# Two-layer adaptive-norm decoder with forgetting and differential attention and squared-ReLU MLP

A Trainium2 kernel in Tile, and a series of changes to it. Each change is traced through the code, then its result is given.

Each weight block of the projections passes through `block`, which loads it by DMA and splits it into a rounded `F32R` high part and a remainder, so that three partial products per tile recover most of the fp32 product. `block` also drives background work: attention tasks from `run_tasks`, the modulation generators `ada_T` and `ada_G` in `side`, and deferred pieces in `later`. Activations are kept transposed in `hT`, attention outputs and MLP hidden tiles share tag `hm`, and PSUM is divided into four `mm` and four `bank` slots. `settle` runs the `finish` functions that turn accumulated modulation sums into `modT` columns and gate rows. Tile derives the semaphores from the order in which the code reads and writes each tile, and it hands a slot on when all accesses to the earlier tile are done.

## The inputs

The reference program's inputs, by name, type and shape:

~~~text
x: float32 [1, 256, 2048]
c: float32 [1, 2048]
positions: int32 [1, 256]
w_ada: float32 [2, 2048, 12288]
b_ada: float32 [2, 12288]
w_in: float32 [2, 2048, 6152]
b_f: float32 [2, 8]
lambda_q1: float32 [2, 64]
lambda_k1: float32 [2, 64]
lambda_q2: float32 [2, 64]
lambda_k2: float32 [2, 64]
subln_g: float32 [2, 128]
w_o: float32 [2, 2048, 2048]
ln1_g: float32 [2, 2048]
ln1_b: float32 [2, 2048]
w_up: float32 [2, 2048, 8192]
w_down: float32 [2, 8192, 2048]
ln2_g: float32 [2, 2048]
ln2_b: float32 [2, 2048]
~~~

## The kernel

This version passes the check below.

~~~python
import math
from contextlib import ExitStack
import numpy as np
import concourse.bass as bass
import concourse.tile as tile
from concourse import mybir
from concourse.masks import make_identity
from concourse._compat import with_exitstack
F32 = mybir.dt.float32
F32R = mybir.dt.float32r
I32 = mybir.dt.int32
AF = mybir.ActivationFunctionType
ALU = mybir.AluOpType
PSUM = bass.MemoryType.PSUM
P = 128
D = 2048
S = 256
NT = S // P
KT = D // P
DEPTH = 2
HD = 128
NF = 8
ND = 8
FW = NF * HD
DFF = 4 * D
GRP = 2048
ROT = 16
HALF = ROT // 2
THETA = 500000.0
ALPHA = (2.0 * DEPTH) ** 0.25
LN_EPS = 1e-5
RMS_EPS = 1e-5
BIG = 1e30
CW = 512
OFF_FQ, OFF_FK, OFF_FV = 0, FW, 2 * FW
OFF_FF = 3 * FW
OFF_DQ = OFF_FF + NF
OFF_DK = OFF_DQ + FW
OFF_DV = OFF_DK + FW
RAW_BUFS = 7
W_BUFS = 3
G_BUFS = 10
E1_BUFS = 8
E2_BUFS = 5
PASSES = [(0, 4), (4, 8), (8, 12), (12, 16)]
SKIP = 2
AHEAD = 10
TAIL = (8, 12)
OTAIL = 8
HOLDS = {(0, 3): 6, (1, 0): 12, (1, 3): 12}
LEAD = 8
WAIT = ((50, 0), (40, 40))
GAP = 2
PREP = 3
FSTART = 3
STEP = ((2, 2), (2, 2))
RATES = ((0.8, 0.8, 1.0, 0.6, 1.2), (1.1, 0.53, 0.64, 0.25))
def lambda_init(layer):
    return 0.8 - 0.6 * math.exp(-0.3 * layer)
def short(v, bits):
    m, e = math.frexp(v)
    return math.ldexp(float(round(m * 2**bits)), e - bits)
@with_exitstack
def decoder(ctx: ExitStack, tc: tile.TileContext, x, c, positions, w_ada, b_ada, w_in, b_f,
            lambda_q1, lambda_k1, lambda_q2, lambda_k2, subln_g, w_o, ln1_g, ln1_b, w_up, w_down,
            ln2_g, ln2_b, out):
    nc = tc.nc
    const = ctx.enter_context(tc.tile_pool(name="const", bufs=1))
    big = ctx.enter_context(tc.tile_pool(name="big", bufs=1))
    wp = ctx.enter_context(tc.tile_pool(name="wp", bufs=1))
    gp = ctx.enter_context(tc.tile_pool(name="gp", bufs=1))
    sm = ctx.enter_context(tc.tile_pool(name="sm", bufs=2))
    psum = ctx.enter_context(tc.tile_pool(name="psum", bufs=4, space=PSUM))
    def bank():
        return psum.tile([P, 512], F32, tag="bank", name="bank", bufs=4)
    def mm():
        return psum.tile([P, 512], F32, tag="mm", name="mm", bufs=4)
    def g4(shape, name, dtype=F32):
        return gp.tile(shape, dtype, tag="g4", name=name, bufs=G_BUFS)
    def e1(shape, name, dtype=F32):
        return sm.tile(shape, dtype, tag="e1", name=name, bufs=E1_BUFS)
    def e2(shape, name):
        return sm.tile(shape, F32, tag="e2", name=name, bufs=E2_BUFS)
    crow = e1([KT, P], "crow")
    nc.sync.dma_start(crow, c.rearrange("b (a p) -> (b a) p", p=P))
    ident = const.tile([P, P], F32, name="ident")
    make_identity(nc, ident)
    pc = bank()
    nc.tensor.transpose(pc[:, 0:KT], crow, ident[0:KT, 0:KT])
    cact = const.tile([P, KT], F32, name="cact")
    nc.scalar.activation(cact, pc[:, 0:KT], AF.Silu)
    xacc = big.tile([P, NT, D], F32, name="xacc")
    ones = const.tile([P, P], F32, name="ones")
    nc.vector.memset(ones, 1.0)
    ones_r = const.tile([P, P], F32R, name="ones_r")
    nc.vector.tensor_copy(ones_r, ones)
    badaT = []
    def bias_T(l):
        r1 = e1([96, P], "r1")
        nc.sync.dma_start(r1, b_ada[l].rearrange("(a p) -> a p", p=P))
        pv = bank()
        nc.tensor.transpose(pv[:, 0:96], r1, ident[0:96, 0:96])
        bT = const.tile([P, 96], F32, name=f"badaT{l}")
        nc.vector.tensor_copy(bT, pv[:, 0:96])
        badaT.append(bT)
    def split_w(raw, a, b, into=None):
        if into is None:
            wh = wp.tile([P, a, b], F32R, tag="wh", name="wh", bufs=W_BUFS)
            wl = wp.tile([P, a, b], F32R, tag="wl", name="wl", bufs=W_BUFS)
        else:
            wh, wl = into
        nc.scalar.copy(wh, raw)
        nc.vector.tensor_sub(wl, raw, wh.bitcast(F32))
        return wh, wl
    def wload(src, a, b, into=None):
        raw = wp.tile([P, a, b], F32, tag="raw", name="raw", bufs=RAW_BUFS)
        nc.sync.dma_start(raw, src)
        return split_w(raw, a, b, into)
    def ada_add(acc, raw, kt, fresh):
        k = cact[:, kt:kt + 1]
        if fresh:
            nc.vector.tensor_scalar(acc, raw, k, None, ALU.mult)
        else:
            nc.vector.scalar_tensor_tensor(acc, raw, k, acc, ALU.mult, ALU.add)
    def ada_T(l, vec, kt0):
        acc = gp.tile([P, 2, CW], F32, tag="acc", name="acc", bufs=1)
        for kt in range(KT):
            raw = wp.tile([P, 2, CW], F32, tag="raw", name="rawa", bufs=RAW_BUFS)
            rows = w_ada[l, kt * P:(kt + 1) * P, :].rearrange("p (v n) -> p v n", n=D)
            nc.sync.dma_start(raw, rows[:, vec:vec + 2, kt0 * P:kt0 * P + CW])
            ada_add(acc, raw, kt, kt == 0)
            if kt < KT - 1:
                yield 1
        def finish():
            ps = bank()
            for f in range(8):
                nc.tensor.matmul(ps[:, f:f + 1], lhsT=acc[:, f // 4, (f % 4) * P:(f % 4 + 1) * P],
                                 rhs=ones[:, 0:1], start=True, stop=True)
            for i in range(2):
                s0 = (vec + i) * KT + kt0
                nc.vector.scalar_tensor_tensor(modT[l, vec + i][:, kt0:kt0 + 4], ps[:, 4 * i:4 * i + 4], float(i),
                                               badaT[l][:, s0:s0 + 4], ALU.add, ALU.add)
        pending[(l, vec, kt0)] = finish
        yield 1
    def ada_G(l, vec):
        gates[l, vec] = []
        for half in range(2):
            c0 = vec * D + half * 1024
            acc = gp.tile([P, 1024], F32, tag="acc", name="acc", bufs=1)
            nc.gpsimd.memset(acc, 0.0)
            nc.sync.dma_start(acc[0:1, :], b_ada[l:l + 1, c0:c0 + 1024])
            for kt in range(KT):
                raw = wp.tile([P, 1024], F32, tag="raw", name="rawa", bufs=RAW_BUFS)
                nc.sync.dma_start(raw, w_ada[l, kt * P:(kt + 1) * P, c0:c0 + 1024])
                ada_add(acc, raw, kt, False)
                if kt < KT - 1:
                    yield 1
            hi, lo = split_w(acc.unsqueeze(1), 1, 1024)
            g = g4([P, 1024], f"gate{l}_{vec}_{half}")
            gates[l, vec].append(g)
            def finish(g=g, hi=hi, lo=lo):
                for q in range(2):
                    qs = slice(q * CW, (q + 1) * CW)
                    ps = bank()
                    nc.tensor.matmul(ps, lhsT=ones_r, rhs=hi[:, 0, qs], start=True, stop=False)
                    nc.tensor.matmul(ps, lhsT=ones_r, rhs=lo[:, 0, qs], start=False, stop=True)
                    nc.scalar.activation(g[:, qs], ps, AF.Identity, bias=ones[:, 0:1])
            pending[(l, vec, "gate", half)] = finish
            yield 1
    modT = {}
    gates = {}
    ready = set()
    pending = {}
    side = []
    rate = [0.0, 0.0]
    later = []
    hold = [0]
    nop = lambda: None
    def want_mod(l, vec, kts=range(0, KT, 4)):
        for v in (vec, vec + 1):
            if (l, v) not in modT:
                modT[l, v] = const.tile([P, KT], F32, name=f"mod{l}_{v}")
        return [ada_T(l, vec, kt0) for kt0 in kts]
    def side_rate(per_block):
        rate[0] = per_block
    def settle(*keys):
        for k in keys or list(pending):
            if k in pending:
                pending.pop(k)()
                ready.add(k)
    def side_pop():
        settle()
        try:
            return next(side[0])
        except StopIteration:
            side.pop(0)
            return 0
    def side_step():
        rate[1] += rate[0]
        while rate[1] >= 1.0 and side:
            rate[1] -= side_pop()
        if not side:
            rate[1] = 0.0
    def side_flush():
        while side:
            side_pop()
        settle()
    def gate_part(key, half):
        side_until(key + ("gate", half))
        return gates[key][half]
    def side_until(*keys):
        while True:
            settle(*keys)
            if all(k in ready for k in keys):
                break
            side_pop()
    tasks = []
    count = [0]
    def spawn(gen, after=0):
        tasks.append([count[0] + after, gen])
    def run_tasks(now=None):
        for t in list(tasks):
            if t[0] <= count[0] or now:
                try:
                    t[0] = count[0] + next(t[1])
                except StopIteration:
                    tasks.remove(t)
    def finish_tasks():
        while tasks:
            run_tasks(True)
    def block(src, a, b, into=None, quiet=False):
        count[0] += 1
        run_tasks()
        settle()
        if hold[0] > 0:
            hold[0] -= 1
        elif not quiet:
            side_step()
        if later:
            later.pop(0)()
        return wload(src, a, b, into)
    def mm3(o, hi, lo, wh, wl, start, stop):
        nc.tensor.matmul(o, lhsT=hi, rhs=wh, start=start, stop=False)
        nc.tensor.matmul(o, lhsT=hi, rhs=wl, start=False, stop=False)
        nc.tensor.matmul(o, lhsT=lo, rhs=wh, start=False, stop=stop)
    def proj(po, lhs, wrows, c0, kt0, kt1, first=True, last=True):
        for kb in range(kt0, kt1, 2):
            wh, wl = block(wrows(kb, 2, c0, CW), 2, CW)
            need_h(kb + AHEAD)
            for j in range(2):
                kt = kb + j
                for t in range(NT):
                    mm3(po[t], lhs(kt, 0, t), lhs(kt, 1, t), wh[:, j, :], wl[:, j, :],
                        first and kt == kt0, last and kt == kt1 - 1)
    def proj_T(po, hT, wrows, c0, kt0, kt1, first=True, last=True):
        for kb in range(kt0, kt1, 2):
            wh, wl = block(wrows(kb, 2, c0, CW), 2, CW)
            need_h(kb + AHEAD)
            for j in range(2):
                kt = kb + j
                for f in range(4):
                    cs = slice(f * P, (f + 1) * P)
                    o = po[f // 2][:, (f % 2) * S:(f % 2 + 1) * S]
                    nc.tensor.matmul(o, lhsT=wh[:, j, cs], rhs=hT[:, kt, 0, :],
                                     start=first and kt == kt0 and f % 2 == 0, stop=False)
                    nc.tensor.matmul(o, lhsT=wh[:, j, cs], rhs=hT[:, kt, 1, :], start=False, stop=False)
                    nc.tensor.matmul(o, lhsT=wl[:, j, cs], rhs=hT[:, kt, 0, :], start=False,
                                     stop=last and kt == kt1 - 1 and f % 2 == 1)
    def proj_tail(po, lhs, wrows, c0, kt0, kt1, done):
        room = big.tile([P, 4, 2, 2, CW], F32R, tag="hT", name="room")
        ws = []
        for i, kb in enumerate(range(kt0, kt1, 2)):
            ws.append(block(wrows(kb, 2, c0, CW), 2, CW, (room[:, i, 0], room[:, i, 1]) if i < 4 else None))
        for t in range(NT):
            for kt in range(kt0, kt1):
                wh, wl = ws[(kt - kt0) // 2]
                j = (kt - kt0) % 2
                mm3(po[t], lhs(kt, 0, t), lhs(kt, 1, t), wh[:, j, :], wl[:, j, :], False, kt == kt1 - 1)
            done(t)
    def rows_of(w):
        def f(kb, a, c0, n):
            return w[kb * P:(kb + a) * P, c0:c0 + n].rearrange("(a p) n -> p a n", p=P)
        return f
    mask = const.tile([P, 2, P], F32, name="mask")
    tri = const.tile([P, 2, P], F32, name="tri")
    sel = const.tile([P, NF], F32, name="sel")
    FL = const.tile([P, S], F32R, name="FL")
    FG = const.tile([P, S], F32, name="FG")
    rowc = const.tile([4 * NF, 5], F32, name="rowc")
    mhalf = const.tile([P, 2], F32, name="mhalf")
    sinT = const.tile([P, NT, HALF], F32, name="sinT")
    cosT = const.tile([P, NT, HALF], F32, name="cosT")
    neglam = const.tile([P, DEPTH], F32, name="neglam")
    subg = const.tile([P, DEPTH], F32, name="subg")
    bfb = const.tile([P, DEPTH, NF], F32, name="bfb")
    lnT = const.tile([P, 4, DEPTH, KT], F32, name="lnT")
    def constants():
        nc.gpsimd.memset(mhalf, -0.5)
        nc.gpsimd.memset(mask, 0.0)
        nc.gpsimd.affine_select(out=mask[:, 1, :], in_=mask[:, 1, :], compare_op=ALU.is_ge, fill=BIG,
                                base=0, pattern=[[-1, P]], channel_multiplier=1)
        nc.gpsimd.memset(tri, 1.0)
        nc.gpsimd.affine_select(out=tri[:, 0, :], in_=tri[:, 0, :], compare_op=ALU.is_ge, fill=0.0,
                                base=0, pattern=[[1, P]], channel_multiplier=-1)
        nc.gpsimd.memset(sel, 0.0)
        nc.gpsimd.memset(FL.bitcast(F32), 0.0)
        nc.gpsimd.memset(FG, 0.0)
        for i in range(4):
            nc.gpsimd.affine_select(out=sel, in_=sel, compare_op=ALU.not_equal, fill=1.0, base=-NF * i,
                                    pattern=[[-1, NF]], channel_multiplier=1)
        nc.gpsimd.memset(rowc, 1.0)
        for i in range(4):
            for base, sign in ((-NF * i, 1), (NF * (i + 1) - 1, -1)):
                nc.gpsimd.affine_select(out=rowc[:, i:i + 1], in_=rowc[:, i:i + 1], compare_op=ALU.is_ge,
                                        fill=0.0, base=base, pattern=[[0, 1]], channel_multiplier=sign)
        nc.gpsimd.affine_select(out=rowc[:, 4:5], in_=rowc[:, 4:5], compare_op=ALU.is_ge, fill=0.0,
                                base=-2 * NF, pattern=[[0, 1]], channel_multiplier=1)
        pos_i = const.tile([P, NT], I32, name="pos_i")
        nc.sync.dma_start(pos_i, positions[0].rearrange("(t p) -> p t", p=P))
        yield
        bias_T(0)
        yield
        pos_f = const.tile([P, NT], F32, name="pos_f")
        nc.vector.tensor_copy(pos_f, pos_i)
        inv_freq = np.float32(THETA) ** (-np.arange(0, ROT, 2, dtype=np.float32) / np.float32(ROT))
        shp = [P, NT, HALF]
        ang = const.tile(shp, F32, name="ang")
        for i in range(HALF):
            nc.vector.tensor_scalar(ang[:, :, i], pos_f, float(inv_freq[i]), None, ALU.mult)
        RND = 1.5 * 2.0**23
        turn = const.tile(shp, F32, name="turn")
        nc.vector.tensor_scalar(turn, ang, 1.0 / (2 * math.pi), None, ALU.mult)
        nc.vector.tensor_scalar(turn, turn, RND, None, ALU.add)
        nc.vector.tensor_scalar(turn, turn, -RND, None, ALU.add)
        th = const.tile(shp, F32, name="th")
        nc.vector.tensor_scalar(th, turn, RND * 2.0**11, None, ALU.add)
        nc.vector.tensor_scalar(th, th, -RND * 2.0**11, None, ALU.add)
        tl = const.tile(shp, F32, name="tl")
        nc.vector.tensor_sub(tl, turn, th)
        c1 = short(2 * math.pi, 11)
        c2 = short(2 * math.pi - c1, 11)
        c3 = 2 * math.pi - c1 - c2
        for part, coef in ((th, c1), (tl, c1), (th, c2), (tl, c2), (turn, c3)):
            nc.vector.scalar_tensor_tensor(ang, part, -coef, ang, ALU.mult, ALU.add)
        PI_IN = 3.1415925
        nc.vector.tensor_scalar(ang, ang, PI_IN, -PI_IN, ALU.min, ALU.max)
        nc.scalar.activation(sinT, ang, AF.Sin)
        nc.scalar.activation(cosT, ang, AF.Sin, scale=0.5)
        nc.vector.tensor_mul(cosT, cosT, cosT)
        nc.vector.tensor_scalar(cosT, cosT, -2.0, 1.0, ALU.mult, ALU.add)
        r2 = e1([P, P], "r2")
        for i, v in enumerate((ln1_g, ln1_b, ln2_g, ln2_b)):
            nc.sync.dma_start(r2[i * 32:(i + 1) * 32], v.rearrange("l (a p) -> (l a) p", p=P))
            yield
        pv = bank()
        nc.tensor.transpose(pv[:, 0:P], r2, ident)
        nc.vector.tensor_copy(lnT, pv[:, 0:P].rearrange("p (v l a) -> p v l a", v=4, l=DEPTH))
        nc.sync.dma_start(bfb, b_f.rearrange("(o l) n -> o l n", o=1).broadcast_to([P, DEPTH, NF]))
        yield
        nc.sync.dma_start(subg, subln_g.rearrange("l p -> p l"))
        yield
        dots = const.tile([P, 2, DEPTH], F32, name="dots")
        for i, (a, b) in enumerate(((lambda_q1, lambda_k1), (lambda_q2, lambda_k2))):
            ta = e1([P, DEPTH, 64], "ta")
            tb = e1([P, DEPTH, 64], "tb")
            for dst, v in ((ta, a), (tb, b)):
                nc.sync.dma_start(dst, v.rearrange("(o l) n -> o l n", o=1).broadcast_to([P, DEPTH, 64]))
                yield
            nc.vector.tensor_mul(ta, ta, tb)
            nc.vector.reduce_sum(dots[:, i, :], ta, axis=mybir.AxisListType.X)
        ex = const.tile([P, 2, DEPTH], F32, name="ex")
        nc.scalar.activation(ex, dots, AF.Exp)
        nc.vector.tensor_sub(neglam, ex[:, 1, :], ex[:, 0, :])
        for l in range(DEPTH):
            nc.vector.tensor_scalar(neglam[:, l:l + 1], neglam[:, l:l + 1], -lambda_init(l), None, ALU.add)
            nc.vector.tensor_scalar(subg[:, l:l + 1], subg[:, l:l + 1], 1.0 - lambda_init(l), None, ALU.mult)
        bias_T(1)
    h_steps = [None, KT, KT]
    def need_h(upto):
        while h_steps[1] < min(upto, h_steps[2]):
            h_steps[1] = next(h_steps[0])
    turned = {}
    def turn(k2):
        pt = bank().rearrange("p (a s) -> p a s", a=2)
        for j in range(2):
            for t in range(NT):
                nc.tensor.transpose(pt[:, j, t * P:(t + 1) * P],
                                    xacc[:, t, (k2 + j) * P:(k2 + j + 1) * P], ident)
        return pt
    def make_h(hT, A, B, kt0, kt1, coef=None):
        for k2 in range(kt0, kt1, 2):
            if coef is not None and k2 % 4 == 0:
                coef(k2)
            pt = turned.pop(k2) if k2 in turned else turn(k2)
            h32 = e2([P, 2, S], "h32")
            for j in range(2):
                kt = k2 + j
                nc.scalar.activation(h32[:, j, :], pt[:, j, :], AF.Identity,
                                     bias=B[:, kt:kt + 1], scale=A[:, kt:kt + 1])
            nc.vector.tensor_copy(hT[:, k2:k2 + 2, 0, :], h32)
            nc.vector.tensor_sub(hT[:, k2:k2 + 2, 1, :], h32, hT[:, k2:k2 + 2, 0, :].bitcast(F32))
            yield k2 + 2
    def add_gated(po, key, ch, stats, last, tiles=range(NT)):
        g = gate_part(key, ch // 2)[:, (ch % 2) * CW:(ch % 2 + 1) * CW]
        cs = slice(ch * CW, (ch + 1) * CW)
        for t in tiles:
            tmp = e2([P, CW], "tmp")
            nc.vector.tensor_mul(tmp, po[t], g)
            nc.vector.tensor_add(xacc[:, t, cs], xacc[:, t, cs], tmp)
            if last:
                nc.vector.bn_stats(stats[:, t, ch, :], xacc[:, t, cs])
    def row_stats(stats, t):
        mv = sm.tile([P, 2], F32, tag="mv", name="mv")
        nc.vector.bn_aggr(mv, stats[:, t])
        ve = sm.tile([P, 1], F32, tag="ve", name="ve")
        nc.vector.tensor_scalar(ve, mv[:, 1:2], LN_EPS, None, ALU.add)
        rs = sm.tile([P, 1], F32, tag="rs", name="rs")
        nc.gpsimd.tensor_tensor(rs, ve, mhalf[:, 0:1], ALU.pow)
        return mv[:, 0:1], rs
    def normalize(t, q, mean, rs):
        xs = xacc[:, t, q * CW:(q + 1) * CW]
        nc.vector.tensor_scalar(xs, xs, mean, rs, ALU.subtract, ALU.mult)
    def norm_first(stats):
        ms = row_stats(stats, 0)
        for q in range(4):
            normalize(0, q, *ms)
    def norm_h(stats, A, B, coef, key, end=KT):
        ms = [None] + [row_stats(stats, t) for t in range(1, NT)]
        hT = big.tile([P, KT, 2, S], F32R, tag="hT", name="hT")
        def steps():
            for q in range(4):
                for t in range(1, NT):
                    normalize(t, q, *ms[t])
                yield from make_h(hT, A, B, q * 4, q * 4 + 4, coef)
        h_steps[:] = [steps(), 0, end]
        hold[0] = HOLDS[key]
        need_h(AHEAD)
        return hT
    def affine_later(g, b):
        def piece(ch):
            cs = slice(ch * CW, (ch + 1) * CW)
            gb = e2([P, CW], "gb")
            nc.sync.dma_start(gb, g[:, cs].broadcast_to([P, CW]))
            bb = e2([P, CW], "bb")
            nc.sync.dma_start(bb, b[:, cs].broadcast_to([P, CW]))
            for t in range(NT):
                xs = xacc[:, t, cs]
                nc.vector.scalar_tensor_tensor(xs, xs, ALPHA, gb, ALU.mult, ALU.mult)
                nc.vector.scalar_tensor_tensor(xs, bb, ALPHA, xs, ALU.mult, ALU.add)
        pieces = [lambda ch=ch: piece(ch) for ch in range(4)]
        return pieces
    def do_later(pieces, wait=4, every=2):
        later.extend([nop] * wait)
        for p in pieces:
            later.extend([p] + [nop] * every)
    def final_rows():
        res = []
        for ch in range(4):
            cs = slice(ch * CW, (ch + 1) * CW)
            gb = g4([P, 2, CW], "gbf")
            nc.sync.dma_start(gb[:, 0, :], ln2_g[DEPTH - 1:DEPTH, cs].broadcast_to([P, CW]))
            nc.sync.dma_start(gb[:, 1, :], ln2_b[DEPTH - 1:DEPTH, cs].broadcast_to([P, CW]))
            res.append(gb)
        return res
    def final(stats, t, gbs):
        mean, rs = row_stats(stats, t)
        for ch in range(4):
            cs = slice(ch * CW, (ch + 1) * CW)
            xs = xacc[:, t, cs]
            nc.vector.scalar_tensor_tensor(xs, xs, mean, gbs[ch][:, 0, :], ALU.subtract, ALU.mult)
            nc.vector.scalar_tensor_tensor(xs, xs, rs, gbs[ch][:, 1, :], ALU.mult, ALU.add)
            nc.sync.dma_start(out[0, t * P:(t + 1) * P, cs], xs)
    def split_out(dst, kt, src):
        nc.scalar.copy(dst[:, kt, 0, :], src)
        nc.vector.tensor_sub(dst[:, kt, 1, :], src, dst[:, kt, 0, :].bitcast(F32))
    def heads_T(raw, name):
        oT = g4([P, 4, S], name)
        for h2 in range(0, 4, 2):
            pt = bank().rearrange("p (a s) -> p a s", a=2)
            for j in range(2):
                for t in range(NT):
                    nc.tensor.transpose(pt[:, j, t * P:(t + 1) * P],
                                        raw[:, t, (h2 + j) * HD:(h2 + j + 1) * HD], ident)
            nc.scalar.copy(oT[:, h2:h2 + 2, :], pt)
        return oT
    def softmax_rows(ps, qt):
        nk = (qt + 1) * P
        m = mask[:, 1, :] if qt == 0 else mask.rearrange("p a k -> p (a k)")
        s = e1([P, S], "s")[:, 0:nk]
        mn = sm.tile([P, 1], F32, tag="mn", name="mn", bufs=4)
        nc.vector.tensor_tensor_reduce(s, ps, m, 1.0, 3.0e38, ALU.add, ALU.min, mn)
        su = sm.tile([P, 1], F32, tag="su", name="su", bufs=4)
        nc.scalar.activation(s, s, AF.Exp, bias=mn, scale=-1.0, accum_out=su)
        rs = sm.tile([P, 1], F32, tag="rs4", name="rs", bufs=4)
        nc.vector.reciprocal(rs, su)
        return s, rs
    def probs_T(p0, p1):
        pt = bank()
        nc.tensor.transpose(pt[:, 0:P], p0, ident)
        nc.tensor.transpose(pt[:, P:2 * P], p1[:, 0:P], ident)
        nc.tensor.transpose(pt[:, 2 * P:3 * P], p1[:, P:2 * P], ident)
        pT = sm.tile([P, 3 * P], F32, tag="pT", name="pT", bufs=2)
        nc.scalar.copy(pT, pt[:, 0:3 * P])
        return pT
    def fox_head(h, qT, kT, V, FR, MX):
        j = h % 4
        ps = bank().rearrange("p (a s) -> p a s", a=2)
        pr = []
        for qt in range(NT):
            nk = (qt + 1) * P
            nc.tensor.matmul(ps[:, qt, 0:nk], lhsT=qT[:, j, qt * P:(qt + 1) * P], rhs=kT[:, j, 0:nk],
                             start=qt == 0, stop=False)
        for qt in range(NT):
            nk = (qt + 1) * P
            nc.tensor.matmul(ps[:, qt, 0:nk], lhsT=FL[:, qt * P:(qt + 1) * P], rhs=FR[:, j, 0:nk],
                             start=False, stop=qt == NT - 1)
        for qt in range(NT):
            p, rs = softmax_rows(ps[:, qt, 0:(qt + 1) * P], qt)
            nc.scalar.mul(p, p, rs)
            pr.append(p)
        yield GAP
        pT = probs_T(*pr)
        yield GAP
        po = bank()
        v = V[h // 4][:, :, (h % 4) * HD:(h % 4 + 1) * HD]
        nc.tensor.matmul(po[:, 0:S], lhsT=v[:, 0, :], rhs=pT[:, 0:S], start=True, stop=False)
        nc.tensor.matmul(po[:, P:S], lhsT=v[:, 1, :], rhs=pT[:, S:S + P], start=False, stop=True)
        split_out(MX, h, po[:, 0:S])
    def diff_head(l, h, qT, kT, V, MX):
        j = h % 4
        pss = [bank().rearrange("p (a s) -> p a s", a=2) for _ in range(2)]
        for qt in range(NT):
            nk = (qt + 1) * P
            for cc in range(2):
                rr = slice(cc * 64, cc * 64 + 64)
                nc.tensor.matmul(pss[cc][:, qt, 0:nk], lhsT=qT[rr, j, qt * P:(qt + 1) * P],
                                 rhs=kT[rr, j, 0:nk], start=True, stop=True)
        pr = []
        for qt in range(NT):
            nk = (qt + 1) * P
            p1, r1 = softmax_rows(pss[1][:, qt, 0:nk], qt)
            nc.vector.tensor_mul(r1, r1, neglam[:, l:l + 1])
            nc.scalar.mul(p1, p1, r1)
            p0, r0 = softmax_rows(pss[0][:, qt, 0:nk], qt)
            nc.vector.scalar_tensor_tensor(p0, p0, r0, p1, ALU.mult, ALU.add)
            pr.append(p0)
        yield GAP
        pT = probs_T(*pr)
        yield GAP
        po = bank()
        v = V[h // 4][:, :, (h % 4) * HD:(h % 4 + 1) * HD]
        nc.tensor.matmul(po[:, 0:P], lhsT=pT[:, 0:P], rhs=v[:, 0, :], start=True, stop=True)
        nc.tensor.matmul(po[:, P:S], lhsT=pT[:, P:S], rhs=v[:, 0, :], start=True, stop=False)
        nc.tensor.matmul(po[:, P:S], lhsT=pT[:, S:S + P], rhs=v[:, 1, :], start=False, stop=True)
        ms = sm.tile([P, NT], F32, tag="ms", name="ms")
        o = e1([P, NT, HD], "o")
        for qt in range(NT):
            nc.scalar.activation(o[:, qt, :], po[:, qt * P:(qt + 1) * P], AF.Square, accum_out=ms[:, qt:qt + 1])
        nc.vector.tensor_scalar(ms, ms, 1.0 / HD, RMS_EPS, ALU.mult, ALU.add)
        ri = sm.tile([P, NT], F32, tag="ri", name="ri")
        nc.gpsimd.tensor_tensor(ri, ms, mhalf, ALU.pow)
        for qt in range(NT):
            nc.scalar.mul(o[:, qt, :], po[:, qt * P:(qt + 1) * P], ri[:, qt:qt + 1])
        yield GAP
        pt = bank()
        for qt in range(NT):
            nc.tensor.transpose(pt[:, qt * P:(qt + 1) * P], o[:, qt, :], ident)
        nc.scalar.mul(MX[:, h, 0, :], pt[:, 0:S], subg[:, l:l + 1])
        nc.vector.scalar_tensor_tensor(MX[:, h, 1, :], pt[:, 0:S], subg[:, l:l + 1], MX[:, h, 0, :].bitcast(F32),
                                       ALU.mult, ALU.subtract)
    def rope(raw):
        v = raw.rearrange("p t (c d) -> p t c d", d=64)
        x1, x2 = v[:, :, :, 0:HALF], v[:, :, :, HALF:ROT]
        cb = cosT.unsqueeze(2).broadcast_to([P, NT, 8, HALF])
        sb = sinT.unsqueeze(2).broadcast_to([P, NT, 8, HALF])
        t = [e1([P, NT, 8, HALF], f"rope{i}") for i in range(4)]
        nc.vector.tensor_mul(t[0], x1, cb)
        nc.vector.tensor_mul(t[1], x2, sb)
        nc.vector.tensor_mul(t[2], x2, cb)
        nc.vector.tensor_mul(t[3], x1, sb)
        nc.vector.tensor_sub(x1, t[0], t[1])
        nc.vector.tensor_add(x2, t[2], t[3])
    def forget(l, hT):
        raw = wp.tile([P, KT, NF], F32, tag="raw", name="fraw", bufs=RAW_BUFS)
        nc.sync.dma_start(raw, w_in[l, :, OFF_FF:OFF_FF + NF].rearrange("(a p) n -> p a n", p=P))
        wf = wp.tile([P, KT, 2 * NF], F32R, tag="wh", name="wf", bufs=W_BUFS)
        nc.scalar.copy(wf[:, :, 0:NF], raw)
        nc.vector.tensor_sub(wf[:, :, NF:2 * NF], raw, wf[:, :, 0:NF].bitcast(F32))
        pw = bank()
        for kt in range(KT):
            nc.tensor.matmul(pw[0:2 * NF], lhsT=wf[:, kt, :], rhs=hT[:, kt].rearrange("p a s -> p (a s)"),
                             start=kt == 0, stop=kt == KT - 1)
        zr = e2([2 * NF, 2, S], "zr")
        nc.scalar.copy(zr, pw[0:2 * NF].rearrange("p (a s) -> p a s", a=2))
        yield 1
        pf = bank()
        for t in range(NT):
            for a in range(2):
                nc.tensor.matmul(pf[:, t * NF:(t + 1) * NF], lhsT=zr[:, a, t * P:(t + 1) * P],
                                 rhs=sel[0:2 * NF, :], start=a == 0, stop=a == 1)
        shp = [P, NT, NF]
        z = sm.tile(shp, F32, tag="fz", name="z", bufs=1)
        nc.vector.tensor_add(z, pf[:, 0:NT * NF].rearrange("p (t n) -> p t n", t=NT),
                             bfb[:, l, :].unsqueeze(1).broadcast_to(shp))
        e = sm.tile(shp, F32, tag="fe", name="e", bufs=1)
        u = sm.tile(shp, F32, tag="fu", name="u", bufs=1)
        nc.vector.scalar_tensor_tensor(e, z, -1.0, z, ALU.mult, ALU.min)
        nc.scalar.activation(e, e, AF.Exp)
        nc.vector.tensor_scalar(u, e, 1.0, None, ALU.add)
        lf = sm.tile([P, NT, 4, NF], F32, tag="fl", name="lf", bufs=1)
        nc.scalar.activation(lf[:, :, 0, :], u, AF.Ln)
        nc.vector.tensor_scalar(u, u, -1.0, None, ALU.add)
        nc.vector.tensor_sub(e, e, u)
        nc.vector.tensor_add(e, e, lf[:, :, 0, :])
        nc.vector.tensor_scalar(z, z, 0.0, None, ALU.min)
        for i in range(4):
            nc.vector.tensor_sub(lf[:, :, i, :], z, e)
        R = 4 * NF
        yield 2
        pcum = bank()
        nc.tensor.matmul(pcum[0:R, 0:S], lhsT=lf[:, 0].rearrange("p a n -> p (a n)"),
                         rhs=tri.rearrange("p a k -> p (a k)"), start=True, stop=False)
        nc.tensor.matmul(pcum[0:R, P:S], lhsT=lf[:, 1].rearrange("p a n -> p (a n)"),
                         rhs=tri[:, 0, :], start=False, stop=True)
        fh = e1([R, S], "fh", F32R)
        nc.scalar.copy(fh, pcum[0:R, 0:S])
        fl = e1([R, S], "fl")
        nc.vector.tensor_sub(fl, pcum[0:R, 0:S], fh.bitcast(F32))
        tA = e1([R, S], "tA")
        nc.vector.tensor_scalar(tA, fh.bitcast(F32), rowc[:, 0:1], -1.0, ALU.mult, ALU.mult)
        tB = e1([R, S], "tB")
        nc.vector.tensor_scalar(tB, fl, rowc[:, 1:2], rowc[:, 4:5], ALU.mult, ALU.subtract)
        nc.vector.tensor_sub(FL[0:R], tA, tB)
        nc.vector.tensor_scalar(tA, fh.bitcast(F32), rowc[:, 2:3], rowc[:, 0:1], ALU.mult, ALU.add)
        nc.vector.tensor_scalar(tB, fl, rowc[:, 3:4], rowc[:, 1:2], ALU.mult, ALU.add)
        nc.vector.tensor_add(FG[0:R], tA, tB)
    def mixer(l, hT, gate_key, stats, passes, done):
        wr = rows_of(w_in[l])
        def lhs(kt, part, t):
            return hT[:, kt, part, t * P:(t + 1) * P]
        cols = ([(f"dv{i}", OFF_DV + i * CW, None) for i in range(2)]
                + [(f"d{n}{g}", o + g * CW, s) for g in range(2)
                   for n, o, s in (("q", OFF_DQ, -float(HD // 2) ** -0.5), ("k", OFF_DK, None))]
                + [(f"fv{i}", OFF_FV + i * CW, None) for i in range(2)]
                + [(f"f{n}{g}", o + g * CW, s) for g in range(2)
                   for n, o, s in (("q", OFF_FQ, -float(HD) ** -0.5), ("k", OFF_FK, None))])
        where = {name: (c0, s) for name, c0, s in cols}
        part = {}
        early = None
        if len(passes) > 1:
            early = big.tile([P, 4, NT, CW], F32, tag="hm", name="early", bufs=2)
        def slot(name):
            if early is not None and name in ("dq0", "dk0", "dq1", "dk1"):
                return early[:, ("dq0", "dk0", "dq1", "dk1").index(name)]
            return g4([P, NT, CW], name)
        def chunk(name, kt0=None, kt1=None, hold=False):
            if kt0 is None:
                kt0, kt1 = (passes[-1][0] if name in part or name in held else 0), KT
            c0, scale = where[name]
            fresh = name not in held
            po = [mm() for _ in range(NT)] if fresh else held.pop(name)
            if name in ("fq0", "fk0", "fq1", "fk1"):
                proj_T(po, hT, wr, c0, kt0, kt1, fresh, not hold)
            else:
                proj(po, lhs, wr, c0, kt0, kt1, fresh, not hold)
            if hold:
                held[name] = po
                return None
            if name not in part:
                r = part[name] = slot(name)
                for t in range(NT):
                    if scale is None:
                        nc.scalar.copy(r[:, t, :], po[t])
                    else:
                        nc.scalar.mul(r[:, t, :], po[t], scale)
            else:
                r = part[name]
                for t in range(NT):
                    if scale is None:
                        nc.vector.tensor_add(r[:, t, :], po[t], r[:, t, :])
                    else:
                        nc.vector.scalar_tensor_tensor(r[:, t, :], po[t], scale, r[:, t, :], ALU.mult, ALU.add)
            return r
        held = {}
        names = [name for name, _, _ in cols[:len(cols) - SKIP]]
        for i, (kt0, kt1, before) in enumerate(passes):
            before()
            if i < len(passes) - 1:
                first = list(held)
                rest = [n for n in names if n not in held]
                tail = rest[-2:] if i < len(passes) - 2 else names[:2]
                for name in first + [n for n in rest if n not in tail] + tail:
                    chunk(name, kt0, kt1, name in tail)
        side_rate(RATES[l][0])
        V = [chunk(f"dv{i}") for i in range(2)]
        need_h(KT)
        spawn(forget(l, hT))
        def prep(raw, name, res):
            rope(raw)
            yield PREP
            res.append(heads_T(raw, name))
        def pair(g):
            qk = []
            for n in ("q", "k"):
                raw = chunk(f"d{n}{g}")
                spawn(prep(raw, f"d{n}T", qk))
                run_tasks()
            return qk
        def diff_later(h, qk, V):
            yield from diff_head(l, h, *qk, V, MXd)
        def fox_later(h, qk, V, FR):
            yield from fox_head(h, *qk, V, FR[0], MXf)
        def fr_later(g, res):
            FR = g4([P, 4, S], "FR", F32R)
            nc.vector.tensor_mul(FR, FG.unsqueeze(1).broadcast_to([P, 4, S]),
                                 sel[:, g * 4:g * 4 + 4].unsqueeze(2).broadcast_to([P, 4, S]))
            res.append(FR)
            yield 0
        MXd = MXf = None
        for g in range(2):
            qk = pair(g)
            if g == 0:
                MXd = big.tile([P, 8, 2, S], F32R, tag="hm", name="MXd", bufs=2)
            side_rate(RATES[l][1])
            for i in range(4):
                spawn(diff_later(g * 4 + i, qk, V), PREP + 1 + i * STEP[0][g])
        V = [chunk(f"fv{i}") for i in range(2)]
        for g in range(2):
            FR = []
            qk = [chunk(f"f{n}{g}").rearrange("p t (h s) -> p (t h) s", h=2) for n in ("q", "k")]
            spawn(fr_later(g, FR))
            if g == 0:
                MXf = big.tile([P, 8, 2, S], F32R, tag="hm", name="MXf", bufs=2)
            for i in range(4):
                spawn(fox_later(g * 4 + i, qk, V, FR), FSTART + i * STEP[1][g])
        def lhs_o(kt, part, t):
            return (MXf if kt < 8 else MXd)[:, kt % 8, part, t * P:(t + 1) * P]
        side_rate(RATES[l][2])
        wo = rows_of(w_o[l])
        def finish(ch, po, t):
            add_gated(po, gate_key, ch, stats, True, [t])
            done(t)
        for chs in ((0, 1), (2,), (3,)):
            pos = [[mm() for _ in range(NT)] for _ in chs]
            final_ch = chs == (3,)
            for kt0 in (8, 0):
                if kt0 == 0:
                    finish_tasks()
                for ch, po in zip(chs, pos):
                    end = kt0 + 8 - (OTAIL if final_ch and kt0 == 0 else 0)
                    proj(po, lhs_o, wo, ch * CW, kt0, end, kt0 == 8, kt0 == 0 and not final_ch)
            if final_ch:
                proj_tail(pos[0], lhs_o, wo, 3 * CW, 8 - OTAIL, 8, lambda t: finish(3, pos[0], t))
            else:
                for ch, po in zip(chs, pos):
                    add_gated(po, gate_key, ch, stats, True)
    def mlp(l, hT, gate_key, stats, done, halves, pieces):
        wu = rows_of(w_up[l])
        def up(c0, kt0, kt1):
            pu = [mm(), mm(), bank(), bank()]
            for kb in range(kt0, kt1, 2):
                wh, wl = block(wu(kb, 2, c0, CW), 2, CW)
                need_h(kb + AHEAD)
                for j in range(2):
                    kt = kb + j
                    for f in range(4):
                        cs = slice(f * P, (f + 1) * P)
                        nc.tensor.matmul(pu[f], lhsT=wh[:, j, cs], rhs=hT[:, kt].rearrange("p a s -> p (a s)"),
                                         start=kt == kt0, stop=False)
                        nc.tensor.matmul(pu[f][:, 0:S], lhsT=wl[:, j, cs], rhs=hT[:, kt, 0, :],
                                         start=False, stop=kt == kt1 - 1)
            return pu
        def up_narrow(c0, kt0, kt1):
            pu = [mm() for _ in range(2)]
            proj_T(pu, hT, wu, c0, kt0, kt1)
            return [p.rearrange("p (f s) -> p f s", f=2) for p in pu]
        def up_out(pu, Hs, fs, part=None):
            for f2 in range(0, 4, 2):
                t2 = e2([P, 2, S], "t2")
                if part is None:
                    for i in range(2):
                        nc.scalar.copy(t2[:, i, :], pu[f2 + i][:, S:2 * S])
                        nc.vector.tensor_add(t2[:, i, :], pu[f2 + i][:, 0:S], t2[:, i, :])
                    nc.vector.scalar_tensor_tensor(t2, t2, 0.0, t2, ALU.max, ALU.mult)
                else:
                    nc.vector.tensor_add(t2, pu[f2 // 2], part[:, f2:f2 + 2, :])
                    nc.scalar.activation(t2, t2, AF.Relu)
                    nc.scalar.activation(t2, t2, AF.Square)
                H = Hs[fs // 2]
                f0 = (fs % 2) * 4 + f2
                nc.scalar.copy(H[:, f0:f0 + 2, 0, :], t2)
                nc.vector.tensor_sub(H[:, f0:f0 + 2, 1, :], t2, H[:, f0:f0 + 2, 0, :].bitcast(F32))
        ysum = []
        parts = {}
        NG = DFF // GRP
        for g in range(NG):
            Hs = [big.tile([P, 8, 2, S], F32R, tag="hm", name="Hs", bufs=2) for _ in range(2)]
            sets = range(GRP // CW)
            if g == 0 and halves is not None:
                for fs in range(LEAD):
                    part = g4([P, 4, S], "part")
                    for i, p in enumerate(up_narrow(fs * CW, 0, 8)):
                        nc.scalar.copy(part[:, 2 * i:2 * i + 2, :], p)
                    parts[fs] = part
                halves()
                side_rate(RATES[l][3])
                do_later(pieces, WAIT[1][0])
            elif g == 0:
                do_later(pieces, WAIT[1][1])
            if g == NG - 1:
                for ch in range(4):
                    for t in range(NT):
                        later.extend([nop, lambda ch=ch, t=t: add_gated(
                            {t: ysum[ch][:, t, :]}, gate_key, ch, stats, False, [t]), nop])
            for fs in sets:
                c0 = g * GRP + fs * CW
                early = parts.pop(c0 // CW, None)
                up_out(up(c0, 0, KT) if early is None else up_narrow(c0, 8, KT), Hs, fs, early)
            def lhs(kt, part, t):
                return Hs[kt // 8][:, kt % 8, part, t * P:(t + 1) * P]
            wd = rows_of(w_down[l, g * GRP:(g + 1) * GRP, :])
            last = g == NG - 1
            for ch in range(4):
                po = [mm() for _ in range(NT)]
                tail = last and ch == 3
                proj(po, lhs, wd, ch * CW, 0, KT - TAIL[l] if tail else KT, True, not tail)
                if tail:
                    def finish(t):
                        add_gated(po, gate_key, ch, stats, True, [t])
                        done(t)
                    proj_tail(po, lhs, wd, ch * CW, KT - TAIL[l], KT, finish)
                elif last:
                    add_gated(po, gate_key, ch, stats, True)
                elif g == 0:
                    y = g4([P, NT, CW], "ysum")
                    for t in range(NT):
                        nc.scalar.copy(y[:, t, :], po[t])
                    ysum.append(y)
                else:
                    for t in range(NT):
                        nc.vector.tensor_add(ysum[ch][:, t, :], po[t], ysum[ch][:, t, :])
    def coeffs(l, vec, ln):
        ll, i = ln
        g, b = lnT[:, i, ll, :], lnT[:, i + 1, ll, :]
        A = sm.tile([P, KT], F32, tag="A", name="A")
        B = sm.tile([P, KT], F32, tag="B", name="B")
        def coef(k0):
            side_until((l, vec, k0))
            ks = slice(k0, k0 + 4)
            nc.vector.tensor_mul(A[:, ks], g[:, ks], modT[l, vec + 1][:, ks])
            nc.vector.tensor_mul(B[:, ks], b[:, ks], modT[l, vec + 1][:, ks])
            nc.vector.tensor_add(B[:, ks], B[:, ks], modT[l, vec][:, ks])
        return A, B, coef, (l, vec)
    def new_stats():
        return sm.tile([P, NT, 4, 6], F32, tag="stats", name="stats")
    hT = big.tile([P, KT, 2, S], F32R, tag="hT", name="hT")
    def x_rows(a, b):
        for t in range(NT):
            nc.sync.dma_start(xacc[:, t, a * P:b * P], x[0, t * P:(t + 1) * P, a * P:b * P])
        yield (b - a) / 4
    def alpha_x(t, a, b):
        nc.scalar.mul(xacc[:, t, a * P:b * P], xacc[:, t, a * P:b * P], ALPHA)
    def first_pass(i):
        a, b = PASSES[i]
        if i == 0:
            side.extend([x_rows(a, b)] + want_mod(0, 0, [a]))
            side_pop()
            for k2 in range(a, b, 2):
                turned[k2] = turn(k2)
            for _ in constants():
                side_pop()
        side_flush()
        h_steps[:] = [make_h(hT, modT[0, 1], modT[0, 0], a, b), a, b]
        need_h(a + AHEAD)
        for t in range(NT):
            later.extend([nop, nop, nop, nop, lambda t=t: alpha_x(t, a, b)])
        if i + 1 < len(PASSES):
            n = PASSES[i + 1]
            side.extend([x_rows(*n)] + want_mod(0, 0, [n[0]]))
            side_rate(4.5 * (n[1] - n[0]) / ((12 - SKIP) * (b - a) / 2))
        else:
            side.append(ada_G(0, 2))
            side.extend(want_mod(0, 3))
    for l in range(DEPTH):
        stats = new_stats()
        if l == 0:
            passes = [(a, b, lambda i=i: first_pass(i)) for i, (a, b) in enumerate(PASSES)]
        else:
            side.extend(want_mod(l, 3))
            hT = norm_h(old, *coeffs(l, 0, (l - 1, 2)))
            do_later(affine_later(ln2_g[l - 1:l], ln2_b[l - 1:l]), WAIT[0][0])
            passes = [(0, KT, nop)]
        mixer(l, hT, (l, 2), stats, passes, lambda t: norm_first(stats) if t == 0 else None)
        early_up = l == 0
        hT = norm_h(stats, *coeffs(l, 3, (l, 0)), 8 if early_up else KT)
        def halves():
            h_steps[2] = KT
            need_h(8 + AHEAD)
        old = new_stats()
        if l + 1 < DEPTH:
            side.extend([ada_G(l, 5)] + want_mod(l + 1, 0) + [ada_G(l + 1, 2)])
            after = lambda t: norm_first(old) if t == 0 else None
        else:
            side.append(ada_G(l, 5))
            rows = []
            def after(t):
                if t == 0:
                    rows.extend(final_rows())
                final(old, t, rows)
        side_rate(RATES[l][4 if early_up else 3])
        mlp(l, hT, (l, 5), old, after, halves if early_up else None, affine_later(ln1_g[l:l + 1], ln1_b[l:l + 1]))
_INS = ["x", "c", "positions", "w_ada", "b_ada", "w_in", "b_f", "lambda_q1", "lambda_k1", "lambda_q2",
        "lambda_k2", "subln_g", "w_o", "ln1_g", "ln1_b", "w_up", "w_down", "ln2_g", "ln2_b"]
def kernel(**inputs):
    import concourse.bacc as bacc
    from concourse.bass_utils import run_bass_kernel_spmd
    nc = bacc.Bacc("TRN2", target_bir_lowering=False, num_devices=1)
    arrays, args = {}, []
    for name in _INS:
        a = np.ascontiguousarray(inputs[name])
        arrays[f"in_{name}_dram"] = a
        args.append(nc.dram_tensor(f"in_{name}_dram", a.shape, mybir.dt.from_np(a.dtype),
                                   kind="ExternalInput").ap())
    args.append(nc.dram_tensor("out_0_dram", (1, S, D), F32, kind="ExternalOutput").ap())
    with tile.TileContext(nc) as tc:
        decoder(tc, *args)
    r = run_bass_kernel_spmd(nc, [arrays], core_ids=[0])
    return r.results[0]["out_0_dram"]
~~~

## The check

Each version is built for the chip and then run in the instruction-level simulator with its race detector on. The run must end, and the outputs must be finite and agree with the reference within bounds. A version can fail by a data race (a PSUM bank conflict among them), a semaphore race, a deadlock, NaN or inf, wrong values, a read of memory that it has not written, or a refusal by the build. The simulator fills memory that was never written with NaN and refuses most reads of bytes that still belong to an earlier tile. Tile gives a tile its slot at its first write; tiles of one tag take their slots in the order in which the code first writes them, while other ready work may be reordered; a deadlock over slots is found when the kernel is built.

## Change 1, to the kernel above

~~~diff
--- before.py
+++ after.py
@@ -1,5 +1,5 @@
 import math
-from contextlib import ExitStack
+from contextlib import ExitStack, nullcontext
 import numpy as np
 import concourse.bass as bass
 import concourse.tile as tile
@@ -34,7 +34,7 @@
 CW = 512
 OFF_FQ, OFF_FK, OFF_FV = 0, FW, 2 * FW
 OFF_FF = 3 * FW
-OFF_DQ = OFF_FF + NF
+OFF_DQ = OFF_FF
 OFF_DK = OFF_DQ + FW
 OFF_DV = OFF_DK + FW
 RAW_BUFS = 7
@@ -51,6 +51,7 @@
 LEAD = 8
 WAIT = ((50, 0), (40, 40))
 GAP = 2
+LATER = 2
 PREP = 3
 FSTART = 3
 STEP = ((2, 2), (2, 2))
~~~

The change sets `OFF_DQ` to `OFF_FF` instead of `OFF_FF + NF`, imports `nullcontext` and adds the constant `LATER`. Two things are to be checked: whether `OFF_DQ`, and `OFF_DK` and `OFF_DV` derived from it, name the columns of `w_in` that hold the differential heads' weights, and whether the columns that `forget` loads at `OFF_FF` belong to the forget gate alone.

`OFF_FF = 3 * FW` is 3072 and `NF` is 8. In the kernel above, the differential queries start at column 3080, the keys at 4104 and the values at 5128, which end at 6151. With `OFF_DQ = OFF_FF` the starts become 3072, 4096 and 5120. `cols` passes them to `proj` through `wrows(kb, 2, c0, CW)`, so every `dq`, `dk` and `dv` chunk loads 512 columns that begin eight too low. All of them lie inside `w_in`, so the build accepts them.

`forget` loads `w_in[l, :, OFF_FF:OFF_FF + NF]`, columns 3072 to 3079. These same eight columns now also open the query of head 0, so they no longer belong to the forget gate alone. The keys open with the last eight query columns, and the values with the last eight key columns.

In each 64-wide group `rope` pairs positions 0 to 7 with 8 to 15. Those positions now hold foreign columns and the true 0 to 7, so wrong pairs are rotated. Scores and values of all eight differential heads are wrong in both layers.

Verdict: it gives wrong values.

Result: the version gave wrong values.

~~~text
output 0 (1, 256, 2048): relative error 1.335e+00 (under 2e-2 is asked for); farthest at (0, 34, 609): -3.821894884109497 for 3.4084463119506836
~~~

## Change 2, to the kernel above

~~~diff
--- before.py
+++ after.py
@@ -51,6 +51,7 @@
 LEAD = 8
 WAIT = ((50, 0), (40, 40))
 GAP = 2
+LATER = 2
 PREP = 3
 FSTART = 3
 STEP = ((2, 2), (2, 2))
@@ -90,10 +91,10 @@
     cact = const.tile([P, KT], F32, name="cact")
     nc.scalar.activation(cact, pc[:, 0:KT], AF.Silu)
     xacc = big.tile([P, NT, D], F32, name="xacc")
-    ones = const.tile([P, P], F32, name="ones")
-    nc.vector.memset(ones, 1.0)
+    one = const.tile([P, 1], F32, name="one")
+    nc.vector.memset(one, 1.0)
     ones_r = const.tile([P, P], F32R, name="ones_r")
-    nc.vector.tensor_copy(ones_r, ones)
+    nc.vector.memset(ones_r.bitcast(F32), 1.0)
     badaT = []
     def bias_T(l):
         r1 = e1([96, P], "r1")
@@ -132,15 +133,20 @@
             if kt < KT - 1:
                 yield 1
         def finish():
-            ps = bank()
-            for f in range(8):
-                nc.tensor.matmul(ps[:, f:f + 1], lhsT=acc[:, f // 4, (f % 4) * P:(f % 4 + 1) * P],
-                                 rhs=ones[:, 0:1], start=True, stop=True)
+            pss = []
             for i in range(2):
+                ps = bank()
+                for f in range(4):
+                    nc.tensor.transpose(ps[:, f * P:(f + 1) * P], acc[:, i, f * P:(f + 1) * P], ident)
+                pss.append(ps)
+            yield
+            for i, ps in enumerate(pss):
+                red = sm.tile([P, 4], F32, tag="red", name="red")
+                nc.vector.reduce_sum(red, ps.rearrange("p (f k) -> p f k", f=4), axis=mybir.AxisListType.X)
                 s0 = (vec + i) * KT + kt0
-                nc.vector.scalar_tensor_tensor(modT[l, vec + i][:, kt0:kt0 + 4], ps[:, 4 * i:4 * i + 4], float(i),
+                nc.vector.scalar_tensor_tensor(modT[l, vec + i][:, kt0:kt0 + 4], red, float(i),
                                                badaT[l][:, s0:s0 + 4], ALU.add, ALU.add)
-        pending[(l, vec, kt0)] = finish
+        pending[(l, vec, kt0)] = [0, finish()]
         yield 1
     def ada_G(l, vec):
         gates[l, vec] = []
@@ -164,8 +170,9 @@
                     ps = bank()
                     nc.tensor.matmul(ps, lhsT=ones_r, rhs=hi[:, 0, qs], start=True, stop=False)
                     nc.tensor.matmul(ps, lhsT=ones_r, rhs=lo[:, 0, qs], start=False, stop=True)
-                    nc.scalar.activation(g[:, qs], ps, AF.Identity, bias=ones[:, 0:1])
-            pending[(l, vec, "gate", half)] = finish
+                    nc.scalar.activation(g[:, qs], ps, AF.Identity, bias=one)
+                yield
+            pending[(l, vec, "gate", half)] = [0, finish()]
             yield 1
     modT = {}
     gates = {}
@@ -184,10 +191,14 @@
     def side_rate(per_block):
         rate[0] = per_block
     def settle(*keys):
-        for k in keys or list(pending):
-            if k in pending:
-                pending.pop(k)()
-                ready.add(k)
+        for k in list(keys or pending):
+            while k in pending and (keys or pending[k][0] <= count[0]):
+                if next(pending[k][1], keys) is keys:
+                    del pending[k]
+                    ready.add(k)
+                elif not keys:
+                    pending[k][0] = count[0] + LATER
+                    break
     def side_pop():
         settle()
         try:
@@ -204,7 +215,7 @@
     def side_flush():
         while side:
             side_pop()
-        settle()
+        settle(*pending)
     def gate_part(key, half):
         side_until(key + ("gate", half))
         return gates[key][half]
@@ -294,7 +305,7 @@
     subg = const.tile([P, DEPTH], F32, name="subg")
     bfb = const.tile([P, DEPTH, NF], F32, name="bfb")
     lnT = const.tile([P, 4, DEPTH, KT], F32, name="lnT")
-    def constants():
+    def masks():
         nc.gpsimd.memset(mhalf, -0.5)
         nc.gpsimd.memset(mask, 0.0)
         nc.gpsimd.affine_select(out=mask[:, 1, :], in_=mask[:, 1, :], compare_op=ALU.is_ge, fill=BIG,
@@ -315,10 +326,9 @@
                                         fill=0.0, base=base, pattern=[[0, 1]], channel_multiplier=sign)
         nc.gpsimd.affine_select(out=rowc[:, 4:5], in_=rowc[:, 4:5], compare_op=ALU.is_ge, fill=0.0,
                                 base=-2 * NF, pattern=[[0, 1]], channel_multiplier=1)
+    def constants():
         pos_i = const.tile([P, NT], I32, name="pos_i")
         nc.sync.dma_start(pos_i, positions[0].rearrange("(t p) -> p t", p=P))
-        yield
-        bias_T(0)
         yield
         pos_f = const.tile([P, NT], F32, name="pos_f")
         nc.vector.tensor_copy(pos_f, pos_i)
@@ -863,17 +873,24 @@
     def first_pass(i):
         a, b = PASSES[i]
         if i == 0:
-            side.extend([x_rows(a, b)] + want_mod(0, 0, [a]))
-            side_pop()
+            side.extend(want_mod(0, 0, [a]))
+            for _ in range(3):
+                side_pop()
+            for _ in x_rows(a, b):
+                pass
+            bias_T(0)
+            masks()
             for k2 in range(a, b, 2):
                 turned[k2] = turn(k2)
-            for _ in constants():
-                side_pop()
         side_flush()
         h_steps[:] = [make_h(hT, modT[0, 1], modT[0, 0], a, b), a, b]
         need_h(a + AHEAD)
         for t in range(NT):
             later.extend([nop, nop, nop, nop, lambda t=t: alpha_x(t, a, b)])
+        if i == 0:
+            rest = constants()
+            for _ in range(12):
+                later.append(lambda: next(rest, None))
         if i + 1 < len(PASSES):
             n = PASSES[i + 1]
             side.extend([x_rows(*n)] + want_mod(0, 0, [n[0]]))
~~~

The change makes each `finish` a staged generator that `settle` advances, sums `acc` by transposes and `reduce_sum`, and defers `constants` through `later`. Two things are to be checked: whether every read of `acc`, `hi` and `lo` by a `finish` stage can complete before its slot is needed again, and whether `modT` and the tiles that `constants` fills are written before their first readers in the code.

Each entry starts as `[0, finish()]`, and `side_pop` calls `settle()` before `next(side[0])`. Zero never exceeds `count[0]`, so stage one precedes the next generator step. In `ada_T` that stage holds all eight transposes of `acc`; the second reads the banks in `pss`, not `acc`. In `ada_G` the `yield` follows the loop over `q`, so stage one holds all four matmuls on `hi` and `lo`. Between their split and the next block's `settle()` stands one `wload`, within three `wh` and `wl` slots. Every last read precedes the write that reuses its slot.

`side_flush` ends with `settle(*pending)`. With keys given, the `while` exhausts each generator whatever `count[0]` is, so the `modT` columns are written before `make_h`; in `norm_h`, `coef` passes its key through `side_until` to the same effect. `bias_T(0)` comes earlier still. In `first_pass(0)` two `turned` banks and two `pss` banks fill exactly four slots; elsewhere the second stage needs no later bank, so it can free the `pss` slots.

`constants` has eleven yields, so twelve `next` calls finish it. They are entries 11 to 22 of `later`, taken one per block. The first three passes make 60 blocks before `forget`, `rope` and `diff_head` are spawned, so their constants are written.

Verdict: it passes the check.

Result: the version passed the check.

## Change 3, on top of change 2

This one passes the check and is taken as given; some later changes start from it.

~~~diff
--- before.py
+++ after.py
@@ -791,11 +791,10 @@
                     for i in range(2):
                         nc.scalar.copy(t2[:, i, :], pu[f2 + i][:, S:2 * S])
                         nc.vector.tensor_add(t2[:, i, :], pu[f2 + i][:, 0:S], t2[:, i, :])
-                    nc.vector.scalar_tensor_tensor(t2, t2, 0.0, t2, ALU.max, ALU.mult)
                 else:
                     nc.vector.tensor_add(t2, pu[f2 // 2], part[:, f2:f2 + 2, :])
-                    nc.scalar.activation(t2, t2, AF.Relu)
-                    nc.scalar.activation(t2, t2, AF.Square)
+                nc.scalar.activation(t2, t2, AF.Relu)
+                nc.scalar.activation(t2, t2, AF.Square)
                 H = Hs[fs // 2]
                 f0 = (fs % 2) * 4 + f2
                 nc.scalar.copy(H[:, f0:f0 + 2, 0, :], t2)
~~~

## Change 4, to the kernel above

~~~diff
--- before.py
+++ after.py
@@ -781,11 +781,10 @@
                     for i in range(2):
                         nc.scalar.copy(t2[:, i, :], pu[f2 + i][:, S:2 * S])
                         nc.vector.tensor_add(t2[:, i, :], pu[f2 + i][:, 0:S], t2[:, i, :])
-                    nc.vector.scalar_tensor_tensor(t2, t2, 0.0, t2, ALU.max, ALU.mult)
                 else:
                     nc.vector.tensor_add(t2, pu[f2 // 2], part[:, f2:f2 + 2, :])
-                    nc.scalar.activation(t2, t2, AF.Relu)
-                    nc.scalar.activation(t2, t2, AF.Square)
+                nc.scalar.activation(t2, t2, AF.Relu)
+                nc.scalar.activation(t2, t2, AF.Square)
                 H = Hs[fs // 2]
                 f0 = (fs % 2) * 4 + f2
                 nc.scalar.copy(H[:, f0:f0 + 2, 0, :], t2)
~~~

The change moves the squared ReLU of `up_out`'s `part is None` branch from one vector instruction to the scalar `Relu` and `Square` pair shared with the other branch. Two things are to be checked: whether `Relu` followed by `Square` on `t2` gives the same values as the removed instruction, and whether both halves of `t2` are fully summed before the shared activations read them.

The removed line applied `ALU.max` with 0.0 to `t2` and `ALU.mult` with `t2`, that is max(t, 0)·t. For t above zero this is t²; for t at or below zero it is zero. `Relu` writes max(t, 0) into `t2`, and `Square` reads this and writes max(t, 0)². For positive t that is t², otherwise zero. Both work in place, element by element, and Tile orders `Square` after the write of `Relu`. The values agree up to rounding.

In the `part is None` branch the loop runs for `i` 0 and 1. For each it copies `pu[f2 + i][:, S:2 * S]` into `t2[:, i, :]` and then adds `pu[f2 + i][:, 0:S]`. The two activations are dedented to the level of the `if`, behind the loop, so they cover `[P, 2, S]` only after four instructions have filled it.

In the `else` branch a single `tensor_add` over `pu[f2 // 2]` and `part[:, f2:f2 + 2, :]` fills both halves. Tile holds `Relu` for these writers, so the split into `H` receives complete squares.

Verdict: it passes the check.

Result: the version passed the check.

## Change 5, on top of change 3

~~~diff
--- before.py
+++ after.py
@@ -191,7 +191,7 @@
     def side_rate(per_block):
         rate[0] = per_block
     def settle(*keys):
-        for k in list(keys or pending):
+        for k in keys or list(pending):
             while k in pending and (keys or pending[k][0] <= count[0]):
                 if next(pending[k][1], keys) is keys:
                     del pending[k]
@@ -215,7 +215,7 @@
     def side_flush():
         while side:
             side_pop()
-        settle(*pending)
+        settle()
     def gate_part(key, half):
         side_until(key + ("gate", half))
         return gates[key][half]
~~~

The change makes `settle` iterate over `keys` directly when keys are given, and makes `side_flush` end with `settle()` instead of `settle(*pending)`. Two things are to be checked: whether the sequence that `settle` walks stays unaltered while entries of `pending` are deleted, and whether `finish` has written the columns of `modT[0, 0]` and `modT[0, 1]` that `make_h` reads once `side_flush` returns in `first_pass`.

`keys` is the tuple built for the call `settle(*keys)`, and the other operand is `list(pending)`, a copy. `del pending[k]` therefore alters neither sequence being walked, and the loop itself is safe.

`first_pass(0)` runs before any `block`, so `count[0]` is 0. The sixteenth step of `ada_T` stores `[0, finish()]` for `(0, 0, 0)`. The next `side_pop` calls `settle()`: 0 <= 0 holds, the transposes are issued, `finish` yields, and the entry becomes `count[0] + LATER`, which is 2. The generator ends, `side` is empty, and `side_flush` reaches its closing `settle()`. Without keys the test is 2 <= 0, so the second stage is left undone.

That stage holds the only writes of columns 0 to 3 of `modT[0, 0]` and `modT[0, 1]`. `need_h(a + AHEAD)` now runs `make_h`, whose first activation takes `bias=B[:, kt:kt + 1]` with `kt` 0 from `modT[0, 0]`, tile `mod0_0`. No write precedes this read in the code, so Tile has nothing to make it wait for, and the read meets memory that was never written.

Verdict: it reads memory that it has not written, or goes out of bounds.

Result: the version read memory that it had not written, or went out of bounds.

~~~text
RuntimeError: Attempt to read data for sbuf tensor mod0_0_105 (id: 28) accessed memory that's uninitialized
~~~

## Change 6, on top of change 3

~~~diff
--- before.py
+++ after.py
@@ -124,7 +124,7 @@
         else:
             nc.vector.scalar_tensor_tensor(acc, raw, k, acc, ALU.mult, ALU.add)
     def ada_T(l, vec, kt0):
-        acc = gp.tile([P, 2, CW], F32, tag="acc", name="acc", bufs=1)
+        acc = gp.tile([P, 2, CW], F32, tag="acc", name="acc", bufs=2)
         for kt in range(KT):
             raw = wp.tile([P, 2, CW], F32, tag="raw", name="rawa", bufs=RAW_BUFS)
             rows = w_ada[l, kt * P:(kt + 1) * P, :].rearrange("p (v n) -> p v n", n=D)
@@ -152,7 +152,7 @@
         gates[l, vec] = []
         for half in range(2):
             c0 = vec * D + half * 1024
-            acc = gp.tile([P, 1024], F32, tag="acc", name="acc", bufs=1)
+            acc = gp.tile([P, 1024], F32, tag="acc", name="acc", bufs=2)
             nc.gpsimd.memset(acc, 0.0)
             nc.sync.dma_start(acc[0:1, :], b_ada[l:l + 1, c0:c0 + 1024])
             for kt in range(KT):
~~~

The change raises `bufs` of tag `acc` from one to two in both `ada_T` and `ada_G`. Two things are to be checked: whether SBUF holds a second `acc` slot beside everything the pools `const`, `big`, `wp`, `gp` and `sm` reserve, and whether each `finish` reads its own `acc` contents before a later tile of that tag takes the slot.

Per partition, with tiles padded to 32 bytes, `const` takes 7.56 KiB. `big` holds `xacc` 16, `hT` 32 and two `hm` slots of 16, together 80. `wp` has seven `raw`, three `wh` and three `wl` slots of 4 KiB, together 52. `gp` has ten `g4` slots of 4 KiB and now two of `acc`, 48. These four sum to 187.56 KiB.

`sm` is the last SBUF pool. Eight `e1` slots of 1 KiB, five `e2` of 2 KiB, two `pT` of 1.5 KiB and 1.81 KiB of small tiles, `red` included, make 22.81. The Trainium skill, "SBUF — State Buffer", gives about 208 KiB usable, which leaves 20.44. The second `acc` slot takes the 4 KiB that `sm` needs.

For the slot's contents, `side_pop` calls `settle()` before `next(side[0])`, so the transposes of `acc` in stage one are traced before another tile of the tag is written. `ada_G` reads its `acc` in `split_w` before it stores `finish`. That place holds, but pool `sm` cannot be placed.

Verdict: the build refuses it.

Result: the version was refused by the build.

~~~text
ValueError: Not enough space for pool "sm" with 22.8125 kb per partition, max_allocated=0 in MemoryType.SB. There was 20.28125 kb per partition left
  Pool allocated at kernel.py:73
  line 942, in kernel: decoder(tc, *args)
~~~
